# A change to a kernel

A Trainium2 kernel in raw Bass. Each change is traced through the code before it is run; then its result is given, and at the end why.

## The inputs

From the reference program:

~~~python
D_MODEL = 1024
BATCH = 1
SEQ = 256
DEPTH = 4
DEC_BATCH = 8
DEC_SEQ = 16
PAST_LEN = 128
CHUNK = 64
N_META = 16
N_MIXERS = 3
N_A = (DEPTH + N_MIXERS - 1) // N_MIXERS
N_B = (DEPTH + N_MIXERS - 2) // N_MIXERS
N_C = DEPTH // N_MIXERS
N_HEADS = 16
N_KV_HEADS = 4
HEAD_DIM = D_MODEL // N_HEADS
GROUP = N_HEADS // N_KV_HEADS
IDX_HEADS = 8
IDX_DIM = 64
TOP_K_MAX = 256
Q_BLOCK = 128
NEG_INF = -1e30
N_BUCKETS = 32
MAX_DISTANCE = 128
D_RNN = D_MODEL
LRU_BLOCKS = 4
LRU_BLOCK = D_RNN // LRU_BLOCKS
CONV_B = 4
LRU_C = 8.0
CONV_C = 3
D_FF = -(-8 * D_MODEL // (3 * 256)) * 256
RMS_EPS = 1e-6
kernel_name = "hybrid_dsa_rglru_shortconv_stream_step"
~~~

The reference program's inputs, by name, type and shape:

~~~text
x_prompt: float32 [1, 256, 1024]
x_sample: float32 [8, 16, 1024]
cache_k: float32 [2, 8, 128, 4, 64]
cache_v: float32 [2, 8, 128, 4, 64]
cache_kidx: float32 [2, 8, 128, 64]
state_h: float32 [1, 8, 1024]
state_conv_b: float32 [1, 8, 3, 1024]
state_conv_c: float32 [1, 8, 2, 1024]
meta_tokens: float32 [16, 1024]
rel_bias: float32 [32, 16]
norm_mix: float32 [4, 1024]
norm_ffn: float32 [4, 1024]
norm_final: float32 [1024]
a_wq: float32 [2, 1024, 1024]
a_wk: float32 [2, 1024, 256]
a_wv: float32 [2, 1024, 256]
a_wo: float32 [2, 1024, 1024]
a_wiq: float32 [2, 1024, 512]
a_wik: float32 [2, 1024, 64]
a_wiw: float32 [2, 1024, 8]
b_wy: float32 [1, 1024, 1024]
b_by: float32 [1, 1024]
b_wx: float32 [1, 1024, 1024]
b_bx: float32 [1, 1024]
b_conv_w: float32 [1, 4, 1024]
b_conv_b: float32 [1, 1024]
b_wr: float32 [1, 4, 256, 256]
b_br: float32 [1, 1024]
b_wi: float32 [1, 4, 256, 256]
b_bi: float32 [1, 1024]
b_lam: float32 [1, 1024]
b_wo: float32 [1, 1024, 1024]
b_bo: float32 [1, 1024]
c_win: float32 [1, 1024, 3072]
c_conv_w: float32 [1, 3, 1024]
c_wo: float32 [1, 1024, 1024]
f_wg: float32 [4, 1024, 2816]
f_wu: float32 [4, 1024, 2816]
f_wd: float32 [4, 2816, 1024]
~~~

## The kernel

This version passes the check below. Parts that the changes do not touch are left out, as marked.

~~~python
from contextlib import ExitStack
import numpy as np
import concourse.bass as bass
from concourse import mybir
F32 = mybir.dt.float32
F32R = mybir.dt.float32r
BF16 = mybir.dt.bfloat16
ALU = mybir.AluOpType
ACT = mybir.ActivationFunctionType
D = 1024
CH = D // 128
META, SEQ = 16, 256
NP_TOK = META + SEQ
NB, NQ, PAST = 8, 16, 128
T = NP_TOK + NB * NQ
# ... lines 16 to 18 left out
HEADS, KVH, HD = 16, 4, 64
# ... lines 20 to 22 left out
KEYS_S = PAST + NQ
KEYS_A = META + 2 * CHUNK
KEYS_B = NP_TOK
# ... lines 26 to 29 left out
REL = NP_TOK - 1
# ... lines 31 to 46 left out
    return k, sum(1 for kd, _ in REC[:k] if kd != "g")
# ... lines 48 to 53 left out
BUCKET_FROM = [0, 1, 2, 3, 4, 5, 6, 7, 8, 12, 16, 23, 32, 46, 64, 91]
def bucket_runs():
    ends = BUCKET_FROM[1:] + [REL + 1]
    runs = []
    for b, (lo, hi) in enumerate(zip(BUCKET_FROM, ends)):
        runs.append((REL - hi + 1, hi - lo, b))
        if b and lo < 128:
            runs.append((REL + lo, min(hi, 128) - lo, 16 + b))
    return runs
XC_P, XC_S = 3 + NP_TOK, 3 + NQ
XCW = XC_P + NB * XC_S
CC_P, CC_S = 2 + NP_TOK, 2 + NQ
# ... lines 66 to 68 left out
def core_groups(a):
    groups = []
    for gp in range(2):
        for t, r0 in ((0, 0), (0, 2), (1, 0), (1, 2)) if gp == 0 else ((0, 0), (1, 0), (0, 2), (1, 2)):
            groups.append([("prompt", gp, (t, gi, r)) for r in (r0, r0 + 1) for gi in range(2)])
        for half in range(2):
            groups.append([("sample", gp, 4 * half + b) for b in range(4)])
        if a == 0:
            groups.append([("meta", gp, 0)])
    return groups
GROUPS = [core_groups(a) for a in range(2)]
ITEMS = [[it for g in GROUPS[a] for it in g] for a in range(2)]
N_IT = [len(i) for i in ITEMS]
IB = [0, N_IT[0]]
# ... lines 83 to 88 stand in the diff
    at, k = [], 0
# ... lines 90 to 104 stand in the diff
def slot_of(a, n):
    g = GROUP_OF[a][n]
    return n - (LAST[a][g] - len(GROUPS[a][g]) + 1)
SLOT_COL = (0, 256, 128, 384)
def fourth(a, k):
    return [g for g, its in enumerate(GROUPS[a]) if len(its) == 4][k]
def out_groups(a):
    og, k = [], 0
    for gp in range(2):
        for its in GROUPS[a]:
            kind, of, what = its[0]
            if of != gp:
                continue
            if kind == "prompt":
                og.append((k + what[0], what[2] == 2))
                k += 2 if what[0] and what[2] else 0
            else:
                og.append((k, True))
                k += 1
    return og, k
OUT, N_OUT = zip(*[out_groups(a) for a in range(2)])
OB = [0, N_OUT[0]]
LAG_NORM, LAG_TURN, LAG_COPY, LAG_PV, LAG_HI, LAG_LO = 1, 3, 4, 5, 6, 7
WO_TAIL = 9
Q_LATE = 8
def dense_steps(a):
    half = N_IT[a] // 2
    steps = [[] for _ in range(N_IT[a] + LAG_PV + 1)]
    for b in range(32):
        steps[b * (half + Q_LATE) // 32].append((b // 8, b % 8))
    first, last = half + Q_LATE, N_IT[a] + LAG_PV - 1
# ... lines 136 to 142 left out
def program(nc, w_all, x_t, params, consts, rel_t, st_b, st_h, st_c, ck_t, cki_t, cv,
            y_t, k_t, v_t, ki_t, h_o, cb_o, cc_o):
    ctx = ExitStack()
    with ctx:
        cursor = [nc.sbuf_base if not callable(nc.sbuf_base) else nc.sbuf_base()]
        cursor[0] = (cursor[0] + 63) // 64 * 64
        def at(name, shape, dt, offset):
            return nc.alloc_sbuf_tensor_at(name, shape, dt, offset=offset)
# ... lines 151 to 153 left out
        def sb(name, shape, dt=F32):
            t = at(name, shape, dt, cursor[0])
            cursor[0] += size(shape, dt)
            return t
        class Region:
            def __init__(self, start, nbytes):
                self.at, self.end = start, start + nbytes
            def sb(self, name, shape, dt=F32):
                t = at(name, shape, dt, self.at)
                self.at += size(shape, dt)
                assert self.at <= self.end, (name, self.at - self.end)
                return t
        def sem(name):
            return ctx.enter_context(nc.semaphore(name))
        x = sb("x", [128, CH, T])
        ra = cursor[0]
        a_hi, a_lo = sb("a_hi", [128, CH, T], F32R), sb("a_lo", [128, CH, T], F32R)
        rb = cursor[0]
        b_hi, b_lo = sb("b_hi", [128, CH, T], F32R), sb("b_lo", [128, CH, T], F32R)
        buf_bytes = cursor[0] - rb
        raw = sb("raw", [128, RING, 1024])
# ... lines 175 to 181 stand in the diff
        cst = sb("cst", [128, NCONST])
        ones = sb("ones", [128, 128])
        ident_b = sb("ident_b", [128, 128], BF16)
        warm = sb("warm", [128, 16])
# ... lines 186 to 192 left out
        small = sb("small", [128, 12, CH])
        kiw = sb("kiw", [128, T])
        mask = [sb("mask_a", [128, KEYS_A], BF16), sb("mask_b", [128, KEYS_B], BF16),
                sb("mask_s", [128, KEYS_S + PAD_S], BF16)]
        fin = sb("fin", [128, 8])
        few = [sb(f"few{n}", [128, 128]) for n in range(2)]
        top8 = sb("top8", [128, 3, 8])
        w_tok = sb("w_tok", [128, 3, IH])
        rel_sb = sb("rel_sb", [16, 32])
        rel_row = sb("rel_row", [16, RELW])
        rh = cursor[0]
# ... lines 204 to 209 stand in the diff
        kz = R.sb("kz", [128, 2, 2, NP_TOK])
        k_s = R.sb("k_s", [128, NB, 2, KEYS_S])
        v_tok = R.sb("v_tok", [128, 5, 256])
        v_c = R.sb("v_c", [128, NB, 256])
        bias_p = R.sb("bias_p", [128, HEADS, NP_TOK])
        bias_s = R.sb("bias_s", [128, 2, KEYS_S])
        bias_m = R.sb("bias_m", [128, 2, META])
        rk = R.at
        ki_s = R.sb("ki_s", [128, NB, KEYS_S])
        few_t = [at(f"few_t{n}", [128, 512], F32, rk + 2048 * n) for n in range(2)]
        work = [R.sb("work_a", [128, KEYS_A]), R.sb("work_b", [128, KEYS_B]), R.sb("work_s", [128, KEYS_S + PAD_S])]
        R = Region(rb, buf_bytes)
        v_f = R.sb("v_f", [128, 2, T])
        qi_t = R.sb("qi_t", [128, 4, SEQ])
        qi_blk = R.sb("qi_blk", [128, NB, 128])
        kiz = R.sb("kiz", [128, 2, NP_TOK])
        NR = 4
        relu_p = [R.sb(f"relu_p{n}", [128, 2 * KEYS_A]) for n in range(NR)]
# ... lines 228 to 238 stand in the diff
        nmx = R.sb("nmx", [128, 8])
        esum = R.sb("esum", [128, 8])
        rinv = R.sb("rinv", [128, 8])
        squared = [gate_s, up_s, silu_s, hid_s, sqsum, sq, std, rstd]
        yg = at("yg", [128, CH, T], F32, ra)
        R = Region(rh, hbytes)
# ... lines 245 to 249 left out
        ti = at("ti", [128, CH, T], F32, rb)
        th = at("th", [128, CH, T], F32, rb + size([128, CH, T], F32))
        cv1 = at("cv1", [128, 2, XCW], F32, rtemp)
        h_last = small[:, 0:9, :]
        R = Region(rh, hbytes)
# ... lines 255 to 258 left out
        assert cursor[0] <= nc.sbuf_usable_end, cursor[0]
        bank = [ctx.enter_context(nc.psum_tensor(f"bank{n}", [128, 512], F32)) for n in range(8)]
# ... lines 261 to 278 left out
        in_bias = sem("in_bias")
        zeroed, ZEROED = sem("zeroed"), 7 + NL
# ... lines 281 to 292 left out
        sc_done = sem("sc_done")
        relu_done = sem("relu_done")
        summed = sem("summed")
        wsum_done = sem("wsum_done")
# ... lines 297 to 307 stand in the diff
        gelu_ready, xb_ready = sem("gelu_ready"), sem("xb_ready")
        rows_set, tap_ready = sem("rows_set"), sem("tap_ready")
        xc_fed = sem("xc_fed")
        gate_out = sem("gate_out")
# ... lines 312 to 322 left out
        def width(item):
            kind, _, what = item
            return (KEYS_A, KEYS_B)[what[0]] if kind == "prompt" else KEYS_S if kind == "sample" else META
        def turned(item):
            kind, _, what = item
            if kind == "prompt":
                return [META, META + 128] if what[0] else [META]
            return [0]
        def dense_bank(a, k):
            return bank[(TILE0[LAYER_OF_A[a]] + 13 + k % 2) % 4]
# ... lines 333 to 343 stand in the diff
            return bank[4 + m] if m < 4 else bank[(t0 + 16 + m) % 4]
        def aff(i, k, c):
            return c if i is None else i * k + c
        C0 = [0, 0, 0, META]
        n = 0
        FED = []
        for l in range(DEPTH):
# ... lines 351 to 362 left out
            FED.append(f)
        FIRST0 = [0, 4, 8, 8]
        OUTS = [6, 6 + 2, 6 + 2 + 1, 6 + 2 + 1 + 6]
        def out_views(a, g, dst):
            kind, gp, what = GROUPS[a][g][0]
            ps = bank[6 + OUT[a][g][0] % 2]
            rows = [slice(0, 64), slice(64, 128)]
# ... lines 370 to 380 left out
        def backwards(v):
            n = v.shape[-1]
            return bass.AP(v.tensor, offset=v.offset + n - 1, ap=[list(v.ap[0]), [-1, n]])
        block = ctx.enter_context(nc.Block())
        @block.sync
        def _(sp):
# ... lines 387 to 398 left out
            for dst, src in ((cst, consts), (stb, st_b), (sth, st_h), (stc, st_c)):
                sp.dma_start(dst[:], src).then_inc(in_small, 16)
# ... lines 401 to 421 left out
            for m in (0, 4):
                sp.wait_ge(y_ready, m + 2)
                sp.dma_start(y_t[:, m:m + 2, :], yg[:, m:m + 2, META:T]).then_inc(y_out, 16)
            sp.wait_ge(y_out, 16 * 4)
        @block.gpsimd
        def _(pool):
            pool.memset(ones[:], 1.0).then_inc(pool_set, 1)
            pool.memset(eps_c[:], EPS).then_inc(pool_set, 1)
            def zeros_of_scores():
                for v in (w_blk, kiz, qi_blk):
                    pool.memset(v[:], 0.0).then_inc(zeroed, 1)
            def zeros_of_core():
                for v in (kz[:], q_blk[:]):
                    pool.memset(v, 0.0).then_inc(zeroed, 1)
            def zeros_of_rows(a):
                for v in lg:
                    pool.memset(v[:], 0.0).then_inc(zeroed, 1)
                pool.wait_ge(ss_done, 2 * LAYER_OF_A[a] + 1)
                pool.memset(v_p[:], 0.0).then_inc(zeroed, 1)
            def zeros_of_turned(a):
# ... lines 442 to 458 stand in the diff
                for pr in range(2):
                    pool.dma_start(bias_s[:, pr, :], bass.AP(scratch.tensor, offset=8 * pr * RELW + RELW - 1 - (REL - PAST) - (KEYS_S - 1),
                                   ap=[[RELW, 8], [1, NQ], [1, KEYS_S]])).then_inc(in_bias, 16)
                    pool.dma_start(bias_m[:, pr, :], bass.AP(scratch.tensor, offset=8 * pr * RELW + RELW - 1 - REL - (META - 1),
                                   ap=[[RELW, 8], [1, NQ], [1, META]])).then_inc(in_bias, 16)
                pool.dma_start(v_c[:], cv[a]).then_inc(in_bias, 16)
            def load_keys(a):
                pool.dma_start(ki_s[0:64, :, 0:PAST], cki_t[a]).then_inc(in_cache, 16)
                pool.dma_start(ki_s[64:128, :, 0:PAST], cki_t[a]).then_inc(in_cache, 16)
                for pr in range(2):
                    pool.dma_start(k_s[:, :, pr, 0:PAST], ck_t[a][:, pr]).then_inc(in_cache, 16)
            def squares(n, m, tile):
                if tile is not None:
# ... lines 472 to 475 left out
                else:
                    pool.wait_ge(acc_ready, acc_count(n, m))
                    pool.tensor_tensor(sq[:], x[:, m, :], x[:, m, :], ALU.mult).then_inc(sq_ready, 1)
                    pool.wait_ge(sq_ready, acc_count(n, m) - n + 1)
                    pool.tensor_tensor(sqsum[:], sqsum[:], sq[:], ALU.add).then_inc(acc_ready, 1)
# ... lines 481 to 486 stand in the diff
                pool.wait_ge(in_small, 64)
                pool.tensor_copy(xe[:, :, XC_P:XCW].rearrange("p c (b w) -> p c b w", b=NB)[:, :, :, 0:3], stb[:]).then_inc(rows_set, 1)
                pool.wait_ge(rows_set, 2)
                def tap(m):
# ... lines 491 to 494 left out
                    pool.tensor_scalar(cv1[:, m % 2, 0:n], xe[:, m, 0:n], par[:, P_CW, m:m + 1], par[:, P_CB, m:m + 1],
                                       ALU.mult, ALU.add).then_inc(tap_ready, 1)
# ... lines 497 to 536 left out
            for l in range(DEPTH):
                if l in LAYER_OF_A:
                    a = LAYER_OF_A.index(l)
# ... lines 540 to 549 left out
                    for gi in range(2):
                        rows = slice(64 * gi, 64 * gi + 64)
                        pool.dma_start(k_t[a][rows, :, 0:NP_TOK], kz[rows, gi, :, :]).then_inc(out_sem, 16)
                    for pr in range(2):
                        pool.dma_start(k_t[a][:, pr, NP_TOK:T].rearrange("p (b q) -> p b q", b=NB),
# ... lines 555 to 561 stand in the diff
                    pool.wait_ge(conv_ready, 3 * CH)
                    pool.tensor_copy(hist_c[:], histories(ce, CC_P, CC_S, 2, 1 + NB)).then_inc(hist, 1)
                    pool.wait_ge(hist, 3)
                    pool.dma_start(cc_o, hist_c[:]).then_inc(out_sem, 16)
# ... lines 566 to 572 left out
        def _(pe):
            def unit(i, u, k, blocks, rhs, c0, ps, first, last, fed_from=None, cols=128, done=True, half=None, after=None):
# ... lines 575 to 578 left out
                for n, (b, kc) in enumerate(blocks):
                    if fed_from is not None:
# ... lines 581 to 584 left out
                    mm = pe.matmul(out, wl, hi[:, kc, c0:T], start=False, stop=(last and n == len(blocks) - 1))
                    if done and n == len(blocks) - 1:
                        mm.then_inc(unit_used, 1)
                    elif half is not None and n == len(blocks) - 1:
                        mm.then_inc(half, 1)
# ... lines 590 to 624 left out
            def attention(l, a):
# ... lines 626 to 645 left out
                for n, c in enumerate((META, META + 128, S0)):
                    mm = pe.transpose(bank[5][:, 8 * n:8 * n + 8], kiw[64:72, c:c + 128], cst[64:72, C_ID + 64:C_ID + 72])
                mm.then_inc(aux_done, 1)
# ... lines 649 to 684 left out
                def values_by_token():
# ... lines 686 to 688 left out
                    for n in range(5):
                        for ch in range(2):
                            col = 256 * (n % 2) + 128 * ch
# ... lines 692 to 695 left out
                            mm = pe.transpose(bank[5 + n // 2][:, col:col + 128], src, ident)
                    mm.then_inc(vt_done, 1)
# ... lines 698 to 705 left out
                def dense(k, b):
# ... lines 707 to 713 left out
                    else:
                        j, kc, ends, (hi, lo) = 17 + 2 * (k - 4) + b // 4, b % 4, (0, 3), (b_hi, b_lo)
# ... lines 716 to 721 left out
                    pe.matmul(out, wh, hi[:, kc, c0:T], start=(kc == ends[0]), stop=False)
                    pe.matmul(out, wh, lo[:, kc, c0:T], start=False, stop=False)
                    mm = pe.matmul(out, wl, hi[:, kc, c0:T], start=False, stop=(kc == ends[1]))
                    if b == 7:
                        mm.then_inc(unit_used, 1)
                    elif k >= 4 and b == 3:
                        mm.then_inc(half_done, 1)
                def logits(n):
                    kind, gp, what = ITEMS[a][n]
                    keys = width(ITEMS[a][n])
                    if n < 2:
                        pe.wait_ge(evacuated, t0 + 12 + n)
                    else:
                        pe.wait_ge(lg_ready, IB[a] + n - 1)
# ... lines 736 to 745 stand in the diff
                        pe.wait_ge(evacuated, t0 + 9 + 4 * gp + 4)
                        pe.matmul(ps, sel_b[:, b, :], mask[2][:, 0:KEYS_S], start=True, stop=False)
                        mm = pe.matmul(ps, q_blk[:, gp, b, :], k_s[:, b, gp, :], start=False, stop=True)
                    else:
                        for gi in range(2):
# ... lines 751 to 781 stand in the diff
                    if kind == "prompt":
                        tiles = [0, 1, 2] if what[0] else [0, 2]
                        col = 128 * what[2]
                        for i in tiles:
                            for gi in range(2):
                                v = 64 * (2 * gp + gi)
                                src = p[:, i, 256 * gi:256 * gi + 256] if i < 2 else few_t[g % 2][:, 256 * gi:256 * gi + 256]
                                mm = pe.matmul(ps[64 * gi:64 * gi + 64, col:col + 256], v_tok[:, i, v:v + 64], src,
                                               start=(i == 0), stop=(i == 2))
                    elif kind == "sample":
                        pe.wait_ge(in_bias, 96 * (a + 1))
                        for n, (_, _, b) in enumerate(GROUPS[a][g]):
                            cols = slice(SLOT_COL[n], SLOT_COL[n] + 128)
                            v = slice(128 * gp, 128 * gp + 128)
                            if n == 0:
                                pe.matmul(ps[:], v_tok[:, 3 + b // 4, v], few_t[g % 2][:], start=True, stop=False)
                            mm = pe.matmul(ps[:, cols], v_c[:, b, v], p[:, 0, cols], start=False, stop=(n == 3))
                    else:
                        mm = pe.matmul(ps[:, 0:128], v_tok[0:META, 2, 128 * gp:128 * gp + 128], p[0:META, 0, 0:128],
                                       start=True, stop=True)
                    mm.then_inc(pv_done, 1)
# ... lines 803 to 813 left out
                pe.wait_ge(lg_ready, IB[a] + N_IT[a])
# ... lines 815 to 865 left out
            for c in range(3):
                for n, v in enumerate((sqsum, gate_s)):
                    mm = pe.matmul(bank[4][:, 8 * c:8 * c + 8], v[:, META + 128 * c:META + 128 * c + 128], ones[:, 0:8],
                                   start=(n == 0), stop=(n == 1))
            mm.then_inc(ss_done, 1)
# ... lines 871 to 873 left out
            pe.matmul(bank[5][:, 0:T - META], ones[:], up_s[:, 0:T - META], start=True, stop=True).then_inc(rows_out, 1)
        @block.scalar
        def _(act):
# ... lines 877 to 879 left out
            def split(i, k, u):
# ... lines 881 to 886 left out
                nc.scalar.activation(w_hi[:, s, :], raw[:, s, :], ACT.Copy).then_inc(hi_ready, 1)
            def normed(n, m, tile, dst, g):
                if tile is not None:
                    act.wait_ge(evacuated, tile + 1)
                nc.scalar.activation(dst[:, m, :], x[:, m, :], ACT.Copy, scale=par[:, g, m:m + 1]).then_inc(xhi, 1)
# ... lines 892 to 895 left out
            def rms(n):
# ... lines 897 to 899 left out
                nc.scalar.activation(std[:], bank[4][:, 0:T], ACT.Sqrt, bias=eps_c[:], scale=1.0 / D).then_inc(std_ready, 1)
            def residual(l, u_end, tile, dst, g):
                table(ACT.Sqrt)
                for m in range(CH):
# ... lines 904 to 907 left out
                    elif g == P_NFIN:
                        act.wait_ge(evacuated, tile + m + 1)
                        nc.scalar.activation(yg[:, m, :], x[:, m, :], ACT.Copy, scale=par[:, g, m:m + 1]).then_inc(gained, 1)
# ... lines 911 to 918 left out
            def ffn(l):
# ... lines 920 to 923 left out
                with act.Fori(0, FCH // 2) as i:
                    for j in range(2):
# ... lines 926 to 930 left out
                        dst = h_hi[:, bass.ds(i * 2 + j, 1), c0:T].rearrange("p o t -> p (o t)")
                        nc.scalar.activation(dst, hid_s[:, c0:T], ACT.Copy).then_inc(hid_hi, 1)
# ... lines 933 to 935 left out
            def attention(l, a):
# ... lines 937 to 941 left out
                def relu(r):
                    act.wait_ge(sc_done, 20 * a + r + 1)
                    src = bank[6 + r % 2]
                    if r < 12:
# ... lines 946 to 948 left out
                        keys = 2 * KEYS_A if r < 4 else KEYS_B
                        dst = relu_p[s % NR][:, 0:keys]
                    else:
# ... lines 952 to 954 left out
                        keys = KEYS_S
                        dst = relu_s[b % 2][:]
                    nc.scalar.activation(dst, src[:, 0:keys], ACT.Relu).then_inc(relu_done, 1)
# ... lines 958 to 961 left out
                for j in (9, 10, 11, 12):
                    split(None, 0, u0 + j + AHEAD)
                    if j == 10 and a == 0:
                        act.wait_ge(set_up, 1)
                        nc.scalar.activation(small[:, 2, :], small[:, 1, :], ACT.Exp, scale=-1.0).then_inc(set_up, 1)
                def exp(n):
                    keys = width(ITEMS[a][n])
                    act.wait_ge(lg_ready, IB[a] + n + 1)
                    b8 = n % 8
# ... lines 971 to 1004 stand in the diff
                        act.wait_ge(out_sem, 16 * OUTS[l])
                    for src, dst in out_views(a, g, b_hi):
                        ins = nc.scalar.activation(dst, src, ACT.Copy)
                    ins.then_inc(o_hi, 1)
                start = [step_of(a, k, 0) for k in range(8)]
                for n in range(N_IT[a] + LAG_HI):
                    if 0 <= n - LAG_COPY < N_IT[a] and USE[a][n - LAG_COPY][2]:
                        copies(n - LAG_COPY)
                    for g, e in enumerate(LAST[a]):
                        if e + LAG_HI == n and OUT[a][g][1]:
                            high(g)
                    if n < N_IT[a]:
# ... lines 1017 to 1021 left out
            def recurrent(l):
                u0, t0 = UNIT0[l], TILE0[l]
                c4, nc4 = par2[:, 2, :], par2[:, 3, :]
                def gelu(m):
                    act.wait_ge(evacuated, t0 + rec_unit("y", m)[1] + 1)
                    nc.scalar.activation(y_b[:, m, :], y_b[:, m, :], ACT.Gelu_apprx_tanh, bias=par[:, P_BY, m:m + 1]).then_inc(gelu_ready, 1)
                def biased(m):
                    act.wait_ge(evacuated, t0 + rec_unit("x", m)[1] + 1)
                    for v in (xe[:, m, 3:XC_P], xe[:, m, XC_P:XCW].rearrange("p (b w) -> p b w", b=NB)[:, :, 3:XC_S]):
                        nc.scalar.activation(v, v, ACT.Identity, bias=par[:, P_BX, m:m + 1]).then_inc(xb_ready, 1)
                def high(m):
                    act.wait_ge(conv_ready, m + 1)
                    nc.scalar.activation(b_hi[:, m, :], xc[:, m, :], ACT.Copy).then_inc(conv_hi, 1)
# ... lines 1035 to 1055 left out
                def merged_high(m):
                    act.wait_ge(yh_ready, m + 1)
                    nc.scalar.activation(b_hi[:, m, :], y_b[:, m, :], ACT.Copy).then_inc(hy_hi, 1)
# ... lines 1059 to 1075 left out
            def conv(l):
                u0, t0 = UNIT0[l], TILE0[l]
                rms(2 * l)
                for m in range(CH):
# ... lines 1080 to 1082 left out
                    nc.scalar.activation(b_hi[:, m, :], hid_s[:], ACT.Copy).then_inc(conv_hi, 1)
# ... lines 1084 to 1105 left out
            nc.scalar.activation(fin[:, 0:3], bank[4][:, 0:24:8], ACT.Sqrt, bias=eps_c[:], scale=1.0 / D).then_inc(std_ready, 1)
# ... lines 1107 to 1110 left out
        def _(dve):
# ... lines 1112 to 1184 left out
            def attention(l, a):
                u0, t0 = UNIT0[l], TILE0[l]
                c0 = C0[l]
                rows = [slice(0, 64), slice(64, 128)]
# ... lines 1189 to 1198 left out
                def indexer_q(j):
# ... lines 1200 to 1203 left out
                    for par_, p in enumerate(rows):
                        c = 64 * par_ + NQ * j
                        ins = nc.vector.tensor_tensor(qi_blk[p, :, c:c + NQ], streams(ps[p, S0:T]), streams(rstd[p, S0:T]), ALU.mult)
# ... lines 1207 to 1210 left out
                for par_, p in enumerate(rows):
                    ins = nc.vector.tensor_copy(kiz[p, par_, :], bank[4][p, 0:NP_TOK])
                ins.then_inc(aux_ready, 1)
                for par_ in range(2):
                    ins = nc.vector.tensor_tensor(
# ... lines 1216 to 1225 left out
                diag = bass.AP(w_blk[:].tensor, offset=w_blk[:].offset, ap=[list(w_blk[:].ap[0]), [128 + NQ, NB], [1, NQ]])
# ... lines 1227 to 1232 left out
                def sums(r):
# ... lines 1234 to 1236 left out
                    keys = (KEYS_A, KEYS_B)[t]
                    w = work[t][:, 0:keys]
                    for n, h in enumerate(heads):
                        src = relu_p[s % NR][:, keys * n:keys * n + keys]
                        if h == 0:
                            ins = nc.vector.tensor_scalar(w, src, w_tok[:, t, 0:1], None, ALU.mult)
                        else:
                            ins = nc.vector.scalar_tensor_tensor(out=w, in0=src, scalar=w_tok[:, t, h:h + 1], in1=w,
# ... lines 1245 to 1247 left out
                    ins.then_inc(summed, 1)
# ... lines 1249 to 1255 left out
                def mask_made(t):
                    nc.vector.tensor_scalar(mask[t][:], work[t][:], TAKEN, MASKED, ALU.not_equal, ALU.mult).then_inc(masks, 1)
                def keys_out(k):
                    ps = done(5 + k)
                    if k == 0:
                        dve.wait_ge(zeroed, ZEROED * a + 4)
# ... lines 1262 to 1270 left out
                def queries_out(m, ps):
                    if m == 0:
                        dve.wait_ge(zeroed, ZEROED * a + 5)
                    gp, r = m // 4, m % 4
                    queries(q_t[:, m, :], ps[:, META - c0:S0 - c0], rstd[:, META:S0])
                    for gi, p in enumerate(rows):
# ... lines 1277 to 1279 left out
                        ins = queries(q_blk[p, gp, 0:NB, c:c + NQ], streams(ps[p, S0 - c0:T - c0]), streams(rstd[p, S0:T]))
                    ins.then_inc(evacuated, 1)
                def values_out():
                    dve.wait_ge(vt_done, a + 1)
                    nc.vector.tensor_copy(v_tok[:, 0:2, :].rearrange("p t c -> p (t c)"), bank[5][:])
                    nc.vector.tensor_copy(v_tok[:, 2:4, :].rearrange("p t c -> p (t c)"), bank[6][:])
                    nc.vector.tensor_copy(v_tok[:, 4, :], bank[7][:, 0:256]).then_inc(vt_ready, 1)
                def spread():
                    dve.wait_ge(zeroed, ZEROED * a + 6 + NL)
                    dve.wait_ge(evacuated, t0 + 9)
                    nc.vector.tensor_copy(v_p[:, :, 4:12, 0:NQ], v_f[:, :, S0:T].rearrange("p c (b q) -> p c b q", b=NB)).then_inc(v_spread, 1)
                    nc.vector.tensor_copy(v_p[:, :, 0:4, 0:META], v_f[:, :, 0:META].rearrange("p c (o q) -> p c o q", o=1)
                                          .to_broadcast([128, 2, 4, META])).then_inc(v_spread, 1)
# ... lines 1293 to 1321 left out
                for _ in range(2):
# ... lines 1323 to 1330 left out
                for _ in range(2):
# ... lines 1332 to 1334 left out
                dve.wait_ge(in_bias, 96 * (a + 1))
                dve.wait_ge(zeroed, ZEROED * a + 6 + NL)
                def reduced(n):
                    kind, gp, what = ITEMS[a][n]
                    keys = width(ITEMS[a][n])
# ... lines 1340 to 1364 stand in the diff
                        ins = nc.vector.tensor_tensor(dst, src, hi.bitcast(F32), ALU.subtract)
                    ins.then_inc(o_ready, 1)
                def half_out(m):
                    if m % 2:
                        dve.wait_ge(unit_used, u0 + 17 + m // 2 + 1)
                    else:
                        dve.wait_ge(half_done, 4 * a + m // 2 + 1)
                    xm = x[:, m, c0:T]
                    nc.vector.tensor_tensor(xm, dense_bank(a, 4 + m)[:, 0:T - c0], xm, ALU.add).then_inc(evacuated, 1)
# ... lines 1374 to 1385 stand in the diff
                                dve.wait_ge(unit_used, u0 + 13 + k + 1)
                                queries_out(4 + k, dense_bank(a, k))
# ... lines 1388 to 1394 stand in the diff
                            split(None, 0, u0 + 13 + k + AHEAD)
                    if n == 2:
                        take(1)
                    if n == 3:
# ... lines 1399 to 1405 left out
            def recurrent(l):
                u0, t0 = UNIT0[l], TILE0[l]
                rows = lambda v: v.rearrange("p (b w) -> p b w", b=NB)
                def copy_out(k, kind, m):
                    if kind == "g":
                        return
                    dve.wait_ge(unit_used, u0 + k + 1)
                    ps = bank[(t0 + rec_unit(kind, m)[1]) % 4]
                    if kind == "y":
# ... lines 1415 to 1419 left out
                def taps(m):
# ... lines 1421 to 1429 left out
                    nc.vector.scalar_tensor_tensor(out=rows(xc[:, m, S0:T]), in0=rows(xe[:, m, XC_P:XCW])[:, :, 3:XC_S], scalar=cw(3),
                                                   in1=rows(cv[:, XC_P:XCW])[:, :, 0:NQ], op0=ALU.mult, op1=ALU.add).then_inc(conv_ready, 1)
                def rest(m):
                    dve.wait_ge(th_ready, m + 1)
                    dve.wait_ge(decays, 2 * m + 1)
                    nc.vector.scalar_tensor_tensor(out=qq[:, m, :], in0=qq[:, m, :], scalar=1.0, in1=th[:, m, :],
                                                   op0=ALU.add, op1=ALU.mult).then_inc(q_ready, 1)
                def recur(m0):
                    pair = (m0, m0 + 1)
                    first = lambda m: rows(xc[:, m, S0:T])[:, :, 0]
                    for m in pair:
                        dve.wait_ge(xs_ready, m + 1)
                        nc.vector.scalar_tensor_tensor(out=xc[:, m, :], in0=ti[:, m, :], scalar=1.0, in1=xc[:, m, :],
                                                       op0=ALU.add, op1=ALU.mult).then_inc(tail, 1)
                    for n, m in enumerate(pair):
                        dve.wait_ge(h0_ready, 2 * m + 2)
                        dve.wait_ge(tail, 3 * m0 + 1 + n)
                        nc.vector.tensor_tensor(first(m), first(m), h0a[:, m, :], ALU.add).then_inc(tail, 1)
                    for n, m in enumerate(pair):
                        dve.wait_ge(tail, 3 * m0 + 3 + n)
                        nc.vector.tensor_tensor_scan(qq[:, m, :], a_r[:, m, :], xc[:, m, :], 0.0, ALU.mult, ALU.add).then_inc(tail, 1)
# ... lines 1451 to 1453 left out
                def low(m):
                    dve.wait_ge(conv_hi, m + 1)
                    nc.vector.tensor_tensor(b_lo[:, m, :], xc[:, m, :], b_hi[:, m, :].bitcast(F32), ALU.subtract).then_inc(xc_fed, 1)
# ... lines 1457 to 1471 left out
            def conv(l):
# ... lines 1473 to 1475 left out
                rows = lambda v: v.rearrange("p (b w) -> p b w", b=NB)
                for m in range(CH):
                    nc.vector.tensor_copy(rows(ce[:, m, CC_P:CCW])[:, :, 0:2], stc[:, m, :, :])
                for m in range(CH):
                    def taken(j, dst):
                        split(None, 0, u0 + 3 * m + j + AHEAD)
                        dve.wait_ge(unit_used, u0 + 3 * m + j + 1)
                        scaled(dst[:], bank[(t0 + 3 * m + j) % 4]).then_inc(evacuated, 1)
# ... lines 1484 to 1607 left out
def kernel(**inputs):
# ... lines 1609 to 1622 left out
    ins = {
# ... lines 1624 to 1635 left out
    ins = {k: np.ascontiguousarray(v) for k, v in ins.items()}
# ... lines 1637 to 1658 left out
~~~

## The check

Each version is built for the chip and then run in the instruction-level simulator with its race detector on. The run must end, and the outputs must be finite and agree with the reference within bounds. A version can fail by a data race, a semaphore race, a deadlock, NaN or inf, wrong values, a read of memory that it has not written, or a refusal by the build. The simulator fills memory that was never written with NaN and refuses most reads of bytes that still belong to an earlier tile. The race detector takes semaphore waits and drains, with what follows from them, as order. Queue order serves between TensorE's matmuls and transposes, except in the row-tile case below; on another engine it does not order a compute instruction's write after an earlier compute instruction's read, whatever the distance. It also counts as data races, when nothing orders them, two engines on one PSUM bank and 32-partition quadrant, reads included; two matmuls from different row tiles of one tiling mode into one bank and quadrant; and two Pool instructions in which different Q7 cores both read or both write the same 16 partitions, the cores being counted from each operand's start partition. A wait on an engine's compute instruction covers its earlier compute instructions. Most reads of SBUF or PSUM bytes last written under another tensor's name are refused, padding included.

## Change 1, to the kernel above

~~~diff
--- before.py
+++ after.py
@@ -83,6 +83,8 @@
 GROUP_OF = [[g for g, its in enumerate(GROUPS[a]) for _ in its] for a in range(2)]
 LAST = [[max(n for n, h in enumerate(GROUP_OF[a]) if h == g) for g in range(len(GROUPS[a]))] for a in range(2)]
 GB = [0, len(GROUPS[0])]
+PROMPT = [[n for n, it in enumerate(ITEMS[a]) if it[0] == "prompt"] for a in range(2)]
+PB = [0, len(PROMPT[0])]
 def buffer_of(a, g):
     return (g - len(GROUPS[a]) // 2 * GROUPS[a][g][0][1]) % 2
 def turn_uses(a):
@@ -90,15 +92,12 @@
     for its in GROUPS[a]:
         kind, _, what = its[0]
         for s in range(len(its)):
-            if kind == "meta":
-                at.append((k, 0, True, None))
+            if kind == "meta" or (kind == "prompt" and what[0]):
+                at.append((k, 0, True))
                 k += 1
-            elif kind == "prompt" and what[0]:
-                at.append((k, 256 * (s % 2), s % 2 == 1, k + 1 if s == 3 else None))
-                k += (0, 1, 0, 2)[s]
             else:
-                at.append((k, 128 * s, s == 3, k + 1 if s == 3 else None))
-                k += (0, 0, 0, 2)[s]
+                at.append((k, s % 2, s % 2 == 1))
+                k += s % 2
     return at, k
 USE, N_USE = zip(*[turn_uses(a) for a in range(2)])
 UB = [0, N_USE[0]]
@@ -175,7 +174,8 @@
         w_hi, w_lo = sb("w_hi", [128, RING, 1024], F32R), sb("w_lo", [128, RING, 1024], F32R)
         rtemp = cursor[0]
         gate_s, up_s, silu_s, hid_s = (sb(n, [128, T]) for n in ("gate_s", "up_s", "silu_s", "hid_s"))
-        v_p = at("v_p", [128, 2, 12, 32], F32, cursor[0])
+        rsq = cursor[0]
+        v_p = at("v_p", [128, 2, 12, 32], F32, rsq)
         sq, sqsum, std, rstd = (sb(n, [128, T]) for n in ("sq", "sqsum", "std", "rstd"))
         par = sb("par", [128, NPAR, CH])
         par2 = sb("par2", [128, 5, CH])
@@ -204,6 +204,8 @@
         h_hi, h_lo = sb("h_hi", [128, FCH, T], F32R), sb("h_lo", [128, FCH, T], F32R)
         hbytes = cursor[0] - rh
         ident = cst[:, C_ID:C_ID + 128]
+        bm = [at("bm0", [128, NP_TOK], F32, rsq), at("bm1", [128, NP_TOK], F32, rsq + 1088), sb("bm2", [128, NP_TOK])]
+        diag = [at(f"diag{n}", [128, 128], F32, rsq + 2176 + 512 * n) for n in range(4)]
         R = Region(rh, hbytes)
         q_t = R.sb("q_t", [128, CH, SEQ])
         q_blk = R.sb("q_blk", [128, 2, NB + 1, 128])
@@ -228,11 +230,11 @@
         relu_s = [R.sb(f"relu_s{n}", [128, KEYS_S]) for n in range(2)]
         w_blk = R.sb("w_blk", [128, NB, 128])
         w_exp = R.sb("w_exp", [128, 128])
-        half_b, pt_bytes = CH * T * 2, 2 * 512 * 4
+        half_b, pt_bytes = CH * T * 2, 3 * 512 * 4
         assert pt_bytes <= half_b
         full_b = size([128, CH, T], F32)
-        pt = [[at("pt00", [128, 2, 512], F32, rb + half_b), at("pt01", [128, 2, 512], F32, rb + full_b + half_b)],
-              [at("pt10", [128, 2, 512], F32, ra), at("pt11", [128, 2, 512], F32, ra + pt_bytes)]]
+        pt = [[at("pt00", [128, 3, 512], F32, rb + half_b), at("pt01", [128, 3, 512], F32, rb + full_b + half_b)],
+              [at("pt10", [128, 3, 512], F32, ra), at("pt11", [128, 3, 512], F32, ra + pt_bytes)]]
         R = Region(rtemp, 4 * T * 4)
         NL = 5
         lg = [R.sb(f"lg{n}", [128, NP_TOK]) for n in range(NL)]
@@ -297,11 +299,12 @@
         masks = sem("masks")
         vt_done, vt_ready = sem("vt_done"), sem("vt_ready")
         lg_done, lg_ready = sem("lg_done"), sem("lg_ready")
-        ex_done, pn_ready = sem("ex_done"), sem("pn_ready")
+        ex_done, diag_ready = sem("ex_done"), sem("diag_ready")
+        rinv_ready, biased_ready = sem("rinv_ready"), sem("biased_ready")
         tr_done = sem("tr_done")
         pt_copied = sem("pt_copied")
         pv_done = sem("pv_done")
-        rinv_ready, few_ready = sem("rinv_ready"), sem("few_ready")
+        few_ready, few_copied = sem("few_ready"), sem("few_copied")
         v_spread = sem("v_spread")
         o_hi, o_ready = sem("o_hi"), sem("o_ready")
         conv_ready, conv_hi = sem("conv_ready"), sem("conv_hi")
@@ -333,11 +336,11 @@
         def logit_bank(a, n):
             return bank[(TILE0[LAYER_OF_A[a]] + 15 + n % 2) % 4]
         GROUPS4 = [sum(len(its) == 4 for its in GROUPS[a]) for a in range(2)]
-        FB = [0, 4 * GROUPS4[0]]
+        FB = [0, GROUPS4[0]]
         def fours(a, g):
             return sum(len(its) == 4 for its in GROUPS[a][:g])
         def uses_upto(a, g):
-            return UB[a] + USE[a][LAST[a][g]][0] + (2 if len(GROUPS[a][g]) == 4 else 1)
+            return UB[a] + USE[a][LAST[a][g]][0] + 1
         def acc_count(n, m):
             return CH * (n - 1) + m
         def out_bank(t0, m):
@@ -442,17 +445,6 @@
                 pool.wait_ge(wsum_done, NB * (a + 1))
                 pool.memset(few_t[0][:], 0.0)
                 pool.memset(few_t[1][:], 0.0).then_inc(zeroed, 1)
-            def few_keys(a):
-                for n, (kind, gp, _) in enumerate(ITEMS[a]):
-                    g, s = GROUP_OF[a][n], slot_of(a, n)
-                    if kind == "meta":
-                        continue
-                    pool.wait_ge(rinv_ready, IB[a] + n + 1)
-                    if fours(a, g) >= 2:
-                        pool.wait_ge(tr_done, uses_upto(a, fourth(a, fours(a, g) - 2)))
-                    c, b8 = (0 if kind == "prompt" else PAST), n % 8
-                    pool.tensor_scalar(few[fours(a, g) % 2][:, 32 * s:32 * s + 16], lg[n % NL][:, c:c + 16], rinv[:, b8:b8 + 1], None,
-                                       ALU.mult).then_inc(few_ready, 1)
             def load_core(a):
                 pool.dma_start(bias_p[:], bass.AP(scratch.tensor, offset=RELW - 1 - (REL - META - 128) - (NP_TOK - 1),
                                                   ap=[[1, 128], [RELW, HEADS], [1, NP_TOK]])).then_inc(in_bias, 16)
@@ -481,6 +473,26 @@
             def histories(rows, first, step_, width, n):
                 v = rows[:, :, first - width:first]
                 return bass.AP(v.tensor, offset=v.offset, ap=[list(v.ap[0]), list(v.ap[1]), [step_, n], [1, width]])
+            def rows_of_core(a):
+                pool.wait_ge(in_bias, 96 * (a + 1))
+                pool.wait_ge(vt_done, a + 1)
+                def biased(j):
+                    _, gp, (t, gi, r) = ITEMS[a][PROMPT[a][j]]
+                    keys = width(ITEMS[a][PROMPT[a][j]])
+                    pool.wait_ge(masks, 3 * a + 1 + t)
+                    if j >= 3:
+                        pool.wait_ge(lg_ready, IB[a] + PROMPT[a][j - 3] + 1)
+                    pool.tensor_tensor(bm[j % 3][:, 0:keys], backwards(bias_p[:, 4 * (2 * gp + gi) + r, 0:keys]), mask[t][:, 0:keys],
+                                       ALU.add).then_inc(biased_ready, 1)
+                j = 0
+                for n in range(N_IT[a]):
+                    while j < len(PROMPT[a]) and PROMPT[a][j] <= n + 2:
+                        biased(j)
+                        j += 1
+                    pool.wait_ge(rinv_ready, IB[a] + n + 1)
+                    if n >= 4:
+                        pool.wait_ge(tr_done, UB[a] + USE[a][n - 4][0] + 1)
+                    pool.tensor_scalar(diag[n % 4][:], ident, rinv[:, n % 8:n % 8 + 1], None, ALU.mult).then_inc(diag_ready, 1)
             def recurrent(l):
                 pool.wait_ge(unit_used, UNIT0[l])
                 pool.memset(xe[:, :, 0:3], 0.0).then_inc(rows_set, 1)
@@ -555,7 +567,7 @@
                                        k_s[:, :, pr, PAST:KEYS_S]).then_inc(out_sem, 16)
                     pool.dma_start(v_t[a], v_f[:]).then_inc(out_sem, 16)
                     zeros_of_turned(a)
-                    few_keys(a)
+                    rows_of_core(a)
                 if l == 1:
                     recurrent(l)
                 if l == 2:
@@ -736,10 +748,8 @@
                     ps = logit_bank(a, n)[:, 0:keys]
                     if kind == "prompt":
                         t, gi, r = what
-                        pe.wait_ge(masks, 3 * a + 1 + t)
                         pe.wait_ge(evacuated, t0 + 9 + 4 * gp + r + 1)
-                        pe.matmul(ps, ident_b[:], mask[t][:, 0:keys], start=True, stop=False)
-                        mm = pe.matmul(ps, q_t[:, 4 * gp + r, 128 * t:128 * t + 128], kz[:, gi, gp, 0:keys], start=False, stop=True)
+                        mm = pe.matmul(ps, q_t[:, 4 * gp + r, 128 * t:128 * t + 128], kz[:, gi, gp, 0:keys], start=True, stop=True)
                     elif kind == "sample":
                         b = what
                         pe.wait_ge(masks, 3 * a + 3)
@@ -751,31 +761,32 @@
                             mm = pe.matmul(ps, q_blk[:, gp, NB, :], kz[:, gi, gp, 0:META], start=(gi == 0), stop=(gi == 1))
                     mm.then_inc(lg_done, 1)
                 def turn(n):
-                    k, col, ends, small = USE[a][n]
+                    k, h, ends = USE[a][n]
                     g, s = GROUP_OF[a][n], slot_of(a, n)
-                    if col == 0:
+                    if h == 0:
                         if k >= 2:
                             pe.wait_ge(pt_copied, UB[a] + k - 1)
                         else:
                             pe.wait_ge(scores_copied, a + 1)
                             pe.wait_ge(vt_ready, a + 1)
-                    pe.wait_ge(pn_ready, IB[a] + n + 1)
+                    pe.wait_ge(diag_ready, IB[a] + n + 1)
+                    ps = bank[4 + k % 2]
                     for i, c in enumerate(turned(ITEMS[a][n])):
-                        mm = pe.transpose(bank[4 + k % 2][:, col + 128 * i:col + 128 * i + 128], lg[n % NL][:, c:c + 128], ident)
+                        mm = pe.matmul(ps[:, 128 * (h + i):128 * (h + i) + 128], lg[n % NL][:, c:c + 128], diag[n % 4][:],
+                                       start=True, stop=True)
+                    if s == 3:
+                        f = fours(a, g)
+                        pe.wait_ge(few_ready, 4 * FB[a] + 4 * f + 4)
+                        mm = pe.transpose(ps[:, 256:384], few[f % 2][:], ident)
                     if ends:
                         mm.then_inc(tr_done, 1)
-                    if small is not None:
-                        if small >= 2:
-                            pe.wait_ge(pt_copied, UB[a] + small - 1)
-                        else:
-                            pe.wait_ge(vt_ready, a + 1)
-                        pe.wait_ge(few_ready, FB[a] + 4 * fours(a, g) + 4)
-                        pe.transpose(bank[4 + small % 2][:, 0:128], few[fours(a, g) % 2][:], ident).then_inc(tr_done, 1)
                 def values(g):
                     kind, gp, what = GROUPS[a][g][0]
                     p = pt[gp][buffer_of(a, g)]
                     og, ends = OUT[a][g]
                     pe.wait_ge(pt_copied, uses_upto(a, g))
+                    if len(GROUPS[a][g]) == 4:
+                        pe.wait_ge(few_copied, FB[a] + fours(a, g) + 1)
                     if og >= 2:
                         pe.wait_ge(o_ready, OB[a] + og - 1)
                     ps = bank[6 + og % 2]
@@ -971,34 +982,25 @@
                     nc.scalar.activation(lg[n % NL][:, 0:keys], lg[n % NL][:, 0:keys], ACT.Exp, bias=nmx[:, b8:b8 + 1],
                                          scale=-1.0, accum_out=esum[:, b8:b8 + 1]).then_inc(ex_done, 1)
                 def copies(n):
-                    k, col, _, small = USE[a][n]
+                    k = USE[a][n][0]
                     kind, gp, what = ITEMS[a][n]
-                    g = GROUP_OF[a][n]
+                    g, s = GROUP_OF[a][n], slot_of(a, n)
                     p, ps = pt[gp][buffer_of(a, g)], bank[4 + k % 2]
                     act.wait_ge(tr_done, UB[a] + k + 1)
                     if g >= 2:
                         act.wait_ge(pv_done, GB[a] + g - 1)
-                    act.wait_ge(zeroed, ZEROED * (a + 1))
-                    if kind == "prompt":
-                        t, gi, r = what
-                        view = p[:].rearrange("p i (g r q) -> p g r i q", g=2, r=2)
-                        if t:
-                            nc.scalar.activation(view[:, :, r % 2, 0:2, :], ps[:].rearrange("p (g i q) -> p g i q", g=2, i=2),
-                                                 ACT.Copy).then_inc(pt_copied, 1)
-                        else:
-                            nc.scalar.activation(view[:, :, :, 0, :], ps[:].rearrange("p (r g q) -> p g r q", g=2, r=2),
-                                                 ACT.Copy).then_inc(pt_copied, 1)
-                    elif kind == "sample":
-                        nc.scalar.activation(p[:, 0, :].rearrange("p (b1 b2 q) -> p b2 b1 q", b1=2, b2=2),
-                                             ps[:].rearrange("p (b2 b1 q) -> p b2 b1 q", b1=2, b2=2), ACT.Copy).then_inc(pt_copied, 1)
+                    if kind == "prompt" and what[0]:
+                        tiles = 3 if s == 3 else 2
+                        c = SLOT_COL[s]
+                        nc.scalar.activation(p[:, 0:tiles, c:c + 128], ps[:, 0:128 * tiles].rearrange("p (i q) -> p i q", i=tiles),
+                                             ACT.Copy).then_inc(pt_copied, 1)
+                    elif kind != "meta":
+                        tiles = 3 if s == 3 else 2
+                        dst = p[:, 0:2, :].rearrange("p i (c q) -> p (i c) q", q=256)[:, 0:tiles, 128 * (s // 2):128 * (s // 2) + 128]
+                        nc.scalar.activation(dst, ps[:, 0:128 * tiles].rearrange("p (i q) -> p i q", i=tiles),
+                                             ACT.Copy).then_inc(pt_copied, 1)
                     else:
                         nc.scalar.activation(p[0:META, 0, 0:128], ps[0:META, 0:128], ACT.Copy).then_inc(pt_copied, 1)
-                    if small is not None:
-                        act.wait_ge(tr_done, UB[a] + small + 1)
-                        for s in range(4):
-                            rows = slice(32 * s, 32 * s + 32)
-                            ins = nc.scalar.activation(few_t[g % 2][rows, SLOT_COL[s]:SLOT_COL[s] + 128], bank[4 + small % 2][rows, 0:128], ACT.Copy)
-                        ins.then_inc(pt_copied, 1)
                 def high(g):
                     act.wait_ge(pv_done, GB[a] + g + 1)
                     if g < 2:
@@ -1340,25 +1342,43 @@
                     dve.wait_ge(lg_done, IB[a] + n + 1)
                     if n >= NL:
                         dve.wait_ge(tr_done, UB[a] + USE[a][n - NL][0] + 1)
-                        dve.wait_ge(few_ready, FB[a] + sum(it[0] != "meta" for it in ITEMS[a][:n - NL + 1]))
                     if kind == "prompt":
                         t, gi, r = what
-                        bias = bias_p[:, 4 * (2 * gp + gi) + r, 0:keys]
+                        j = PROMPT[a].index(n)
+                        dve.wait_ge(biased_ready, PB[a] + j + 1)
+                        bias = bm[j % 3][:, 0:keys]
                     elif kind == "sample":
-                        bias = bias_s[:, gp, :]
+                        bias = backwards(bias_s[:, gp, :])
                     else:
-                        bias = bias_m[:, gp, :]
-                    nc.vector.tensor_tensor_reduce(lg[n % NL][:, 0:keys], logit_bank(a, n)[:, 0:keys], backwards(bias), -1.0, 3.0e38,
+                        bias = backwards(bias_m[:, gp, :])
+                    nc.vector.tensor_tensor_reduce(lg[n % NL][:, 0:keys], logit_bank(a, n)[:, 0:keys], bias, -1.0, 3.0e38,
                                                    ALU.add, ALU.min, nmx[:, n % 8:n % 8 + 1]).then_inc(lg_ready, 1)
-                def normalise(n):
-                    keys = width(ITEMS[a][n])
+                def inverse(n):
                     dve.wait_ge(ex_done, IB[a] + n + 1)
-                    b8 = n % 8
-                    nc.vector.reciprocal(rinv[:, b8:b8 + 1], esum[:, b8:b8 + 1]).then_inc(rinv_ready, 1)
+                    nc.vector.reciprocal(rinv[:, n % 8:n % 8 + 1], esum[:, n % 8:n % 8 + 1]).then_inc(rinv_ready, 1)
+                def few_keys(n):
+                    kind, gp, _ = ITEMS[a][n]
+                    if kind == "meta":
+                        return
+                    f, s = fours(a, GROUP_OF[a][n]), slot_of(a, n)
+                    if f >= 2:
+                        dve.wait_ge(tr_done, UB[a] + USE[a][LAST[a][fourth(a, f - 2)]][0] + 1)
                     dve.wait_ge(rinv_ready, IB[a] + n + 1)
-                    many = {"prompt": slice(META, keys), "sample": slice(0, PAST), "meta": slice(0, META)}[ITEMS[a][n][0]]
-                    nc.vector.tensor_scalar(lg[n % NL][:, many], lg[n % NL][:, many], rinv[:, b8:b8 + 1], None,
-                                            ALU.mult).then_inc(pn_ready, 1)
+                    c = 0 if kind == "prompt" else PAST
+                    nc.vector.tensor_scalar(few[f % 2][:, 32 * s:32 * s + 16], lg[n % NL][:, c:c + 16], rinv[:, n % 8:n % 8 + 1], None,
+                                            ALU.mult).then_inc(few_ready, 1)
+                def few_out(g):
+                    kind, gp, what = GROUPS[a][g][0]
+                    p = pt[gp][buffer_of(a, g)]
+                    turned = p[:, 2, 384:512] if kind == "prompt" and what[0] else p[:, 1, 128:256]
+                    dve.wait_ge(pt_copied, uses_upto(a, g))
+                    if g >= 2:
+                        dve.wait_ge(pv_done, GB[a] + g - 1)
+                    dve.wait_ge(zeroed, ZEROED * (a + 1))
+                    for s in range(4):
+                        at_s = slice(32 * s, 32 * s + 32)
+                        ins = nc.vector.tensor_copy(few_t[g % 2][at_s, SLOT_COL[s]:SLOT_COL[s] + 128], turned[at_s, :])
+                    ins.then_inc(few_copied, 1)
                 def low(g):
                     dve.wait_ge(o_hi, OB[a] + OUT[a][g][0] + 1)
                     for (src, dst), (_, hi) in zip(out_views(a, g, b_lo), out_views(a, g, b_hi)):
@@ -1374,12 +1394,19 @@
                 start = [step_of(a, k, 0) for k in range(8)]
                 ends = [step_of(a, k, 7) for k in range(4)] + [step_of(a, 4 + m // 2, 4 * (m % 2) + 3) for m in range(8)]
                 for n in range(N_IT[a] + LAG_LO):
+                    for g, e in enumerate(LAST[a]):
+                        if e + LAG_PV == n and len(GROUPS[a][g]) == 4:
+                            few_out(g)
                     if n < N_IT[a]:
                         reduced(n)
+                    if 0 <= n - 2 < N_IT[a]:
+                        few_keys(n - 2)
                     if n == 0:
                         split(None, 0, u0 + 12 + AHEAD)
                     if 0 <= n - LAG_NORM < N_IT[a]:
-                        normalise(n - LAG_NORM)
+                        inverse(n - LAG_NORM)
+                    if n == N_IT[a] + LAG_LO - 1:
+                        low(len(LAST[a]) - 1)
                     for k in range(12):
                         if ends[k] + 1 == n:
                             if k < 4:
@@ -1388,7 +1415,7 @@
                             else:
                                 half_out(k - 4)
                     for g, e in enumerate(LAST[a]):
-                        if e + LAG_LO == n and OUT[a][g][1]:
+                        if e + LAG_LO == n < N_IT[a] + LAG_LO - 1 and OUT[a][g][1]:
                             low(g)
                     for k in range(8):
                         if start[k] + 1 == n:
~~~

### Trace

1. The hunks, in order.
- `PROMPT`, `PB`: indices of prompt items.
- `turn_uses`: one use per t=1 prompt or meta item, one per pair otherwise.
- `rsq`: names the start of `sq`; `v_p` stays there.
- New `bm[0..2]`, `diag[0..3]`; `bm0`, `bm1`, `diag` alias `sq`, `sqsum`, `std`, `v_p`.
- `pt` grows to three planes.
- Semaphores `diag_ready`, `biased_ready`, `few_copied` added, `pn_ready` dropped.
- `FB`, `uses_upto` recounted.
- Pool `few_keys` removed, `rows_of_core` added (writes `bm`, `diag`).
- PE `logits`: prompt mask matmul and `masks` wait removed.
- PE `turn`: matmul with `diag` into banks 4/5, `few` transpose into columns 256:384; `values` waits on `few_copied`.
- ACT `copies`: new views into `pt`, `zeroed` wait and `few_t` copies removed.
- DVE: `reduced` reads `bm`, loses a `few_ready` wait; `inverse`, `few_keys`, `few_out` new; last `low` moved.

2. Layout. T = 400, so each of `sq`, `sqsum`, `std`, `rstd` is 1600 bytes. `bm0` 0..1088, `bm1` 1088..2176, `diag` 2176..4224; `rstd` starts at 4800 and is untouched, which `queries_out` needs. `pt_bytes` = 6144 ≤ `half_b` = 6400. `pt00` spans rb+6400..12544, inside `b_hi` (12800); `pt11` ends at ra+12288, inside `a_hi`. `bm2` adds 1088 bytes; the total cannot be formed.

3. Does `bm` overwrite `v_p` (0..3072) while it is read? `pool.wait_ge(vt_done, a + 1)` follows the transposes of `values_by_token`, which follow `spread`. `sq` and `sqsum` of the next norm are written by Pool's `squares` after `evacuated`; the `residual_pairs` behind it follows the last `reduced` and all `turn` matmuls through `unit_used`/`first_done`. The `std` readers are left out.

4. Uses for a=0, gp=0. Items 0-3 (t=0): k=0,0,1,1. Items 4-7: k=2,2,3,3. Items 8-11 (t=1): k=4..7; 12-15: 8..11. Samples 16-23: k=12,12,13,13,14,14,15,15. Meta 24: k=16. N_IT[0]=50. One `tr_done` and one `pt_copied` per use; `uses_upto(0,0)` = 2. For pairs h=0 writes columns 0:128, h=1 128:256; for t=1 items 0:256; `few` lands on 256:384 at s=3. No overlap. Bank reuse: `pe.wait_ge(pt_copied, UB[a] + k - 1)` covers the copy of use k-2.

5. `diag` ring. Pool writes `diag[n % 4]` after `tr_done ≥ USE[n-4]+1`. For n=4 this is value 1, raised by `turn(1)`, which needs `diag_ready ≥ 2` only. The longest case, n-4 with h=0, needs turn(n-3), which needs diag n-3: no cycle. `rinv[n % 8]`: `inverse(n+8)` follows `reduced(n+8)`, which waits on turn(n+3), which waited on diag n+3; Pool's read of `rinv` n lies before that.

6. `bm` ring. `biased(j)` waits `lg_ready ≥ PROMPT[j-3]+1`, the reader of the slot. At n=0 Pool emits j=0,1,2; at n=1 j=3 waits for `reduced(0)`. `reduced(n)` needs Pool to reach trip n-2, hence `rinv_ready` for n-3, issued on DVE at step n-2. After the samples, j=16 (item 25) waits on item 13: long met. `masks ≥ 3a+1+t` replaces the PE wait. Both Pool operands start at partition 0, so each core stays on its own 16 partitions. The negative step on Pool is not shown refused or allowed; the Trainium skill does not say.

7. The removed `few_ready` wait in `reduced`. Is the write to `lg[n % 5]` still ordered after `few_keys(n-5)` reads it? Both now run on DVE, where queue order does not order a write after a read. DVE order per step m: `few_out`, `reduced(m)`, `few_keys(m-2)`, `inverse(m-1)`. `few_keys(n-5)` is at step n-3, after `inverse(n-4)`? No: `inverse(n-4)` is also at step n-3 and comes after `few_keys(n-5)`. `few_keys(n-3)` at step n-1 does `dve.wait_ge(rinv_ready, IB[a] + n + 1)` for item n-3, that is `inverse(n-3)` at step n-2. A wait on that instruction covers the earlier `few_keys(n-5)`, and it precedes `reduced(n)` at step n. For n=5: `few_keys(2)` at step 4 waits on `inverse(2)` of step 3, after `few_keys(0)` of step 2. When n-3 is meta (n=27) `few_keys(24)` returns early; `few_keys(23)` at step 25 waits on `inverse(23)` at step 24, issued after `few_keys(22)` in that step. Closed.

8. `few[f % 2]`. DVE writes after `tr_done` of the last use of group f-2, which sits on the transpose itself (`mm` is reassigned, `ends` is true at s=3). PE waits `few_ready ≥ 4*FB+4f+4`; four increments per group of four. `few_keys(3)` is at DVE step 5, `turn(3)` at PE step 6. Does `reduced(5)` before it block? It waits `tr_done ≥ 1`, from `turn(1)`, needing no `few`. `reduced(n)` needs at most turn(n-4), whose `few_keys(n-4)` is at step n-2. The first write of the padding columns of `few` is left out; the columns written are unchanged.

9. Views in `copies`. For t=1, s=3: planes 0..2 at column `SLOT_COL[3]` = 384, so `few` lands in `p[:, 2, 384:512]`, as `few_out` reads. For pairs, `(i c)` gives tiles p[0,0:256], p[0,256:512], p[1,0:256]. At s=1 offset 0: slot 0 to column 0, slot 1 to 256. At s=3 offset 128: slot 2 to 128, slot 3 to 384, `few` to `p[:, 1, 128:256]`. These equal `SLOT_COL` = (0, 256, 128, 384), and every column `values` reads is written. The matmul gives out[key, query] = lg[query, key]·rinv[query], the normalised transpose. For meta, `lg[:, 0:128]` holds finite leftovers and only rows 0:META are copied.

10. `few_out(g)` reads `pt` on DVE; ACT later rewrites it. `values(g)` waits `few_copied`, and `copies` waits `pv_done ≥ g-1`. `buffer_of` for a=0: 14 groups, gp=1 gives (g-7)%2 in its own pair of tensors, so reuse is at distance 2. `few_t[g % 2]` is guarded by the same `pv_done` wait and by `zeroed`. Timing: `few_out(0)` opens DVE step 8, `copies(3)` is at ACT step 7 before `exp(7)`, `turn(3)` needs `few_keys(3)` and diag 3. No cycle. Each copy has one input, with source and destination in the same quadrant.

11. The third plane in region `rb`. `pt00` now reaches rb+12544. Occupants: `v_f` 0..3200, `qi_t` to 7296, `qi_blk` to 11392, `kiz` to 13568. `pt01` spans rb+19200..25344: `relu_p` 13568..18176 if KEYS_A=144, `relu_s` to 19328, `w_blk` to 23424, `w_exp` to 23936. Newly covered are the tail of `qi_blk`, part of `kiz`, `w_blk` and `w_exp`, all index-score data; `turn` waits `scores_copied` at k<2 and `copies` follows `tr_done`; Pool's zeroing precedes the scores. `b_hi` bytes 6400.. are chunks 4-7, written by `high` for gp=1, after `pv_done` of groups beyond gp=0. The added span of `pt10`/`pt11` (to ra+12288) stays in `a_hi`, read by the late query tiles; their matmuls on those chunks stand on PE before the `turn` matmuls whose `tr_done` precedes those copies.

12. The moved `low`. At n = N_IT+6 only the last group has e+7 = n; it is issued once, earlier in the step, with `o_hi` from ACT step N_IT+5. Count of `o_ready` unchanged.

13. Weighing. No printed line yields a race, cycle or unwritten read. The riskiest new access is `reduced(n)` overwriting `lg` after the same-engine read in `few_keys(n-5)`, closed by the `rinv_ready` wait in the later `few_keys`. Open remain SBUF space for `bm2` and the reversed Pool operand. The forecast is a pass.

Verdict before the run: it passes the check (chance of passing: 66 in 100).

### Result

The version passed the check. It also gave the right result on a Trainium2 chip.

## Why change 1 passed

A near version failed with a data race:

~~~text
PsumBankConflict: PSUM bank conflict (core 0): Activation READ(bank5) and the earlier PE WRITE(bank5) both use PSUM bank 5, partitions 0-31, and nothing orders them: the earlier instruction is PE instruction #413 and engine Activation is only synchronized with PE instructions through #412.
Prior Instruction I-1918 :  PE Matmult wait:S[few_ready]>=4 out=[dt.float32@bank5_set+256:[[512, 128], [1, 128]]] in=[dt.float32@cst_68_set:[[280, 128], [1, 128]], dt.float32@few0_86_set:[[128, 128], [1, 128]]] start_tensor_calc=True stop_tensor_calc=True is_transpose=True tile_size=(128, 128) tile_position=(0, 0)  update:S[few_turned]++1
[cut]
~~~

From that version to this one (the hunks that bear on the fault; 5 others are left out):

~~~diff
--- before.py
+++ after.py
@@ -336,9 +338,4 @@
         GROUPS4 = [sum(len(its) == 4 for its in GROUPS[a]) for a in range(2)]
         FB = [0, GROUPS4[0]]
-        def turned_bank(k):
-            n, c = ((4, 0), (5, 0), (4, 256))[k % 3]
-            return bank[n][:, c:c + 256]
-        def few_bank(f):
-            return bank[5][:, 256 + 128 * (f % 2):384 + 128 * (f % 2)]
         def fours(a, g):
             return sum(len(its) == 4 for its in GROUPS[a][:g])
@@ -768,22 +765,20 @@
                     g, s = GROUP_OF[a][n], slot_of(a, n)
                     if h == 0:
-                        if k >= 3:
-                            pe.wait_ge(pt_copied, UB[a] + k - 2)
+                        if k >= 2:
+                            pe.wait_ge(pt_copied, UB[a] + k - 1)
                         else:
                             pe.wait_ge(scores_copied, a + 1)
                             pe.wait_ge(vt_ready, a + 1)
                     pe.wait_ge(diag_ready, IB[a] + n + 1)
-                    ps = turned_bank(k)
+                    ps = bank[4 + k % 2]
                     for i, c in enumerate(turned(ITEMS[a][n])):
                         mm = pe.matmul(ps[:, 128 * (h + i):128 * (h + i) + 128], lg[n % NL][:, c:c + 128], diag[n % 4][:],
                                        start=True, stop=True)
+                    if s == 3:
+                        f = fours(a, g)
+                        pe.wait_ge(few_ready, 4 * FB[a] + 4 * f + 4)
+                        mm = pe.transpose(ps[:, 256:384], few[f % 2][:], ident)
                     if ends:
                         mm.then_inc(tr_done, 1)
-                    if s == 3:
-                        f = fours(a, g)
-                        if f >= 2:
-                            pe.wait_ge(few_copied, FB[a] + f - 1)
-                        pe.wait_ge(few_ready, 4 * FB[a] + 4 * f + 4)
-                        pe.transpose(few_bank(f), few[f % 2][:], ident).then_inc(few_turned, 1)
                 def values(g):
                     kind, gp, what = GROUPS[a][g][0]
@@ -991,20 +986,18 @@
                     kind, gp, what = ITEMS[a][n]
                     g, s = GROUP_OF[a][n], slot_of(a, n)
-                    p, ps = pt[gp][buffer_of(a, g)], turned_bank(k)
+                    p, ps = pt[gp][buffer_of(a, g)], bank[4 + k % 2]
                     act.wait_ge(tr_done, UB[a] + k + 1)
                     if g >= 2:
                         act.wait_ge(pv_done, GB[a] + g - 1)
-                    if kind == "prompt":
-                        t, gi, r = what
-                        view = p[:].rearrange("p i (g r q) -> p g r i q", g=2, r=2)
-                        if t:
-                            nc.scalar.activation(view[:, gi, r % 2, :, :], ps.rearrange("p (i q) -> p i q", i=2),
-                                                 ACT.Copy).then_inc(pt_copied, 1)
-                        else:
-                            nc.scalar.activation(view[:, :, r % 2, 0, :], ps.rearrange("p (g q) -> p g q", g=2),
-                                                 ACT.Copy).then_inc(pt_copied, 1)
-                    elif kind == "sample":
-                        nc.scalar.activation(p[:, 0, :].rearrange("p (b1 b2 q) -> p b2 b1 q", b1=2, b2=2)[:, s // 2],
-                                             ps.rearrange("p (b1 q) -> p b1 q", b1=2), ACT.Copy).then_inc(pt_copied, 1)
+                    if kind == "prompt" and what[0]:
+                        tiles = 3 if s == 3 else 2
+                        c = SLOT_COL[s]
+                        nc.scalar.activation(p[:, 0:tiles, c:c + 128], ps[:, 0:128 * tiles].rearrange("p (i q) -> p i q", i=tiles),
+                                             ACT.Copy).then_inc(pt_copied, 1)
+                    elif kind != "meta":
+                        tiles = 3 if s == 3 else 2
+                        dst = p[:, 0:2, :].rearrange("p i (c q) -> p (i c) q", q=256)[:, 0:tiles, 128 * (s // 2):128 * (s // 2) + 128]
+                        nc.scalar.activation(dst, ps[:, 0:128 * tiles].rearrange("p (i q) -> p i q", i=tiles),
+                                             ACT.Copy).then_inc(pt_copied, 1)
                     else:
                         nc.scalar.activation(p[0:META, 0, 0:128], ps[0:META, 0:128], ACT.Copy).then_inc(pt_copied, 1)
@@ -1376,12 +1369,14 @@
                                             ALU.mult).then_inc(few_ready, 1)
                 def few_out(g):
-                    f = fours(a, g)
-                    dve.wait_ge(few_turned, FB[a] + f + 1)
+                    kind, gp, what = GROUPS[a][g][0]
+                    p = pt[gp][buffer_of(a, g)]
+                    turned = p[:, 2, 384:512] if kind == "prompt" and what[0] else p[:, 1, 128:256]
+                    dve.wait_ge(pt_copied, uses_upto(a, g))
                     if g >= 2:
                         dve.wait_ge(pv_done, GB[a] + g - 1)
                     dve.wait_ge(zeroed, ZEROED * (a + 1))
                     for s in range(4):
-                        p = slice(32 * s, 32 * s + 32)
-                        ins = nc.vector.tensor_copy(few_t[g % 2][p, SLOT_COL[s]:SLOT_COL[s] + 128], few_bank(f)[p, :])
+                        at_s = slice(32 * s, 32 * s + 32)
+                        ins = nc.vector.tensor_copy(few_t[g % 2][at_s, SLOT_COL[s]:SLOT_COL[s] + 128], turned[at_s, :])
                     ins.then_inc(few_copied, 1)
                 def low(g):
~~~

The most exposed place is the bank that takes the `few` transpose. The rule comes from the check and the Trainium skill's "PSUM — Partial Sum Buffer": two engines may not use one bank and quadrant unordered, even at disjoint columns.

In the near version `few_bank(f)` lay in `bank[5]`, columns 256 up, and `mm.then_inc(tr_done, 1)` was issued before the transpose. For group 0, use k=1 mapped to `bank[5]` columns 0:256. The message names I-1918, the transpose into `bank5_set+256` after `few_ready>=4`, as PE #413, with Activation synchronized only through #412. The read is likely `copies` of use 1, which waited on `tr_done` alone. The skill says such collisions raise an error and corrupt reads on the chip; the near version there: not run.

Here `mm = pe.transpose(ps[:, 256:384], few[f % 2][:], ident)` stands before `if ends:`, so `tr_done` fires on the transpose, and `act.wait_ge(tr_done, UB[a] + k + 1)` covers it. Each use owns all of `bank[4 + k % 2]`, reused after `pe.wait_ge(pt_copied, UB[a] + k - 1)`. `few_out` reads SBUF `pt` instead of PSUM, so DVE no longer reads bank 5 for `few`. The kernel before the change was protected likewise: `copies` waited on `tr_done` for the `small` use.

The trace in hindsight. The forecast was right. Steps 4 and 8 hold the deciding facts (bank reuse wait; `tr_done` "sits on the transpose itself"), but step 4's "No overlap" tests columns rather than banks, and step 13 ranks the `lg` overwrite as riskiest.

Step 8 is unproved in "`turn(3)` at PE step 6": the PE loop is left out, and `LAG_COPY` = 4 puts `copies(3)` at 7, `LAG_TURN` = 3 gives 6 only by assumption; unverified rather than shown. 

Steps 3, 8 and 11 rested on left-out lines (`std` readers, `few` padding, `scores_copied`, KEYS_A=144). Step 3's order through `residual_pairs` is not shown either: the lines that hold its call and its `evacuated` increments are left out. The pass settles the space for `bm2` and the reversed Pool operand, which also ran correctly on the chip.

To carry over. When a TensorE write is added to a PSUM bank that ScalarE or VectorE evacuates, check that the increment the reader waits on sits on the last TensorE write into that bank before the read, or on a later TensorE matmul or transpose, or follows from a wait or drain that covers that write; disjoint columns within one bank and quadrant give no protection.
